# A change to a kernel

A Trainium2 kernel in raw Bass. Each change is traced through the code before it is run; then its result is given, and at the end why.

## The inputs

From the reference program:

~~~python
D_MODEL = 1024
BATCH = 1
SEQ = 2048
DEPTH = 2
CTX_LEN = 256
GRID_W = 64
EPS = 1e-6
N_DIR = 2
W_BRANCH = D_MODEL // 4
D_MIX = 4 * W_BRANCH
ML_HEADS = 4
ML_DH = W_BRANCH // ML_HEADS
ML_CHUNK = 128
DA_HEADS = 4
DA_V = W_BRANCH // DA_HEADS
DA_QK = DA_V // 2
Q_BLOCK = 128
ROPE_BASE = 10000.0
ROPE_AXIS = DA_QK // 2
SSM_HEADS = 4
SSM_P = W_BRANCH // SSM_HEADS
SSM_D_INNER = SSM_HEADS * SSM_P
SSM_GROUPS = 2
SSM_N = 128
SSM_CONV = 3
SSM_CHUNK = 128
SSM_XBC = SSM_D_INNER + 2 * SSM_GROUPS * SSM_N
HG_HEADS = 4
HG_DK = W_BRANCH // HG_HEADS
HG_DV = W_BRANCH // HG_HEADS
HG_CHUNK = 16
D_IN = sum(n for _, n in SEGMENTS)
kernel_name = "hybrid_mlstm_diffattn_ssd_hgrn2_prefix_dit"
F32 = jnp.float32
~~~

The reference program's inputs, by name, type and shape:

~~~text
x: float32 [1, 2048, 1024]
c: float32 [1, 1024]
ctx: float32 [1, 256, 1024]
c_ctx: float32 [1024]
w_mod: float32 [2, 1024, 3072]
b_mod: float32 [2, 3072]
norm_g: float32 [2, 1024]
w_in: float32 [2, 1024, 4632]
w_out: float32 [2, 1024, 1024]
ml_gate_b: float32 [2, 2, 2, 4]
ml_norm_g: float32 [2, 256]
da_lambda: float32 [2, 4, 32]
da_norm_g: float32 [2, 64]
ss_conv_w: float32 [2, 3, 768]
ss_conv_b: float32 [2, 768]
ss_dt_bias: float32 [2, 2, 4]
ss_a_log: float32 [2, 2, 4]
ss_d: float32 [2, 4]
ss_norm_g: float32 [2, 256]
hg_lower: float32 [2, 2, 256]
hg_norm_g: float32 [2, 256]
final_g: float32 [1024]
~~~

## The kernel

This version passes the check below. Parts that the changes do not touch are left out, as marked.

~~~python
from contextlib import ExitStack
import itertools
import math
import numpy as np
import concourse.bass as bass
from concourse import mybir
F32 = mybir.dt.float32
BF16 = mybir.dt.bfloat16
ALU = mybir.AluOpType
ACT = mybir.ActivationFunctionType
AX = mybir.AxisListType
P = 128
# ... lines 13 to 24 left out
LEVELS = 7
# ... lines 26 to 46 left out
ST_ML, ST_HG, ST_SS = 0, 130, 258
def dram_constants():
# ... lines 49 to 51 left out
    tri = np.stack([le, le.T, lt.T, lt], 1)
    mats = np.zeros((P, 2 * LEVELS, P), np.float32)
# ... lines 54 to 93 left out
class Steps:
    def __init__(self, eng, sem):
        self.eng, self.sem, self.n = eng, sem, 0
# ... lines 97 to 100 left out
    def wait(self, n=None):
        self.eng.wait_ge(self.sem, self.n if n is None else n)
# ... lines 103 to 105 left out
    def clear(self):
        self.wait()
        self.eng.sem_clear(self.sem)
# ... lines 109 to 122 left out
    def __init__(self, nc, ins, out, preset=()):
# ... lines 124 to 132 left out
    def sb(self, c, name, shape, dt=F32):
        return c.enter_context(self.nc.sbuf_tensor(f"{self.tag}_{name}", shape, dt))
# ... lines 135 to 148 left out
def modulation(k):
    nc = k.nc
    IN = 2
    NB = 6
    GATE = 4
    with ExitStack() as c:
# ... lines 155 to 169 left out
        with nc.Block() as block:
# ... lines 171 to 209 left out
            def _(act):
# ... lines 211 to 213 left out
                A(t0[:], cc[:], ACT.Exp, scale=-1.0).then_inc(s["sigma_e"], 1)
                act.wait_ge(s["lb_e"], 1)
                A(hd[:, :, :, 2], hd[:, :, :, 1], ACT.Exp).then_inc(s["act_step"], 1)
# ... lines 217 to 254 left out
            def _(pe):
                T = nc.tensor.matmul
# ... lines 257 to 284 left out
def load_block(k, eng, l, i, some):
    for n in some:
        at = 0
        for lo, w in COLUMNS[i % len(COLUMNS)][n % 2]:
            rows = k.x["w_in"][l, (n // 2) * 512:(n // 2 + 1) * 512, lo:lo + w].rearrange("(k p) n -> p k n", p=P)
            eng.dma_start(k.raw[i % 2][n][:, :, at:at + w], rows).then_inc(k.b_in[i % 2], 16)
# ... lines 291 to 293 left out
    before = sum(parts(n) for n in range(i % 2, 3 * len(COLUMNS), 2))
# ... lines 295 to 299 left out
def projection(k, l):
# ... lines 301 to 360 left out
    def at_least(eng, sem, value):
        if value > 0:
            eng.wait_ge(sem, value)
    with ExitStack() as c:
# ... lines 365 to 367 left out
        S = [many(f"S{m}", 4, [P, HK, P]) for m in range(MEMBERS)]
# ... lines 369 to 386 left out
        def produced(eng, q, name):
            eng.wait_ge(s["product"], products(q) + PROD[name])
        def written(eng, q, a, h):
            if (a, h) == (1, 1) and not simple(q):
                eng.wait_ge(s["c22_made"], full(q + 1))
                return
            n = SIMPLE[a][h] if simple(q) else [["A", "E"], ["D", None]][a][h]
            eng.wait_ge(s[f"free_{n}"], made(n, q + 1))
# ... lines 395 to 397 left out
        with nc.Block() as program:
            @program.sync
            def _(sp):
# ... lines 401 to 431 left out
                def store(q):
                    b, t, v, done = block(q), 2 * pair(q), u[q % 2], s[f"st_u{q % 2}"]
                    def both(lo, w, at):
                        sp.dma_start(k.u[t:t + 2, :, lo:lo + w].rearrange("t p n -> p t n"), v[:, :, at:at + w]).then_inc(done, 16)
                    if b == 0:
# ... lines 437 to 440 left out
                        sp.dma_start(k.xbc[t + 1:t + 3, 1:P + 1, 0:xw].rearrange("t p n -> p t n"), v[:, :, 0:xw]).then_inc(done, 16)
                        for a in range(2):
                            if t + a not in (0, CT):
                                sp.dma_start(k.xbc[t + a, P + 1:P + 2, 0:xw], v[0:1, a, 0:xw]).then_inc(done, 16)
                            if t + a not in (CT - 1, NT - 1):
                                sp.dma_start(k.xbc[t + a + 2, 0:1, 0:xw], v[P - 1:P, a, 0:xw]).then_inc(done, 16)
# ... lines 447 to 469 left out
                    if b == 3:
                        for h in range(2):
                            written_half(sp, q, h)
                            sp.dma_start(k.gin[:, t:t + 2, 12 * h:12 * h + 12], v[:, :, 512 * h + 256:512 * h + 268]).then_inc(done, 16)
# ... lines 474 to 532 left out
            def _(gp):
# ... lines 534 to 551 left out
                def convolve(m):
                    g, c, t = jobs[m]
                    v = cx[m % 2]
                    gp.wait_ge(s[f"taps_in{m % 2}"], 16 * sum(3 + new_bias(n) for n in range(m % 2, m + 1, 2)))
# ... lines 556 to 623 left out
            def _(act):
# ... lines 625 to 647 left out
                def gates_of(q):
# ... lines 649 to 668 left out
                    A(sig, sig, ACT.Exp, scale=-1.0).then_inc(s["sig"], 1)
                def conv_gate(m):
# ... lines 671 to 673 left out
                    A(v[:, 1], v[:, 1], ACT.Exp, scale=-1.0).then_inc(s["conv_sig"], 1)
# ... lines 675 to 684 left out
                def between(q):
                    n = of_block(1, q + 1)
                    if block(q) == 1:
                        act.wait_ge(s["lf_key"], n)
                        A(h2[:], h2[:], ACT.Exp, scale=1.0 if l else -1.0).then_inc(s["kk_ready"], 1)
# ... lines 690 to 727 left out
            def _(dve):
# ... lines 729 to 838 left out
                for q in range(N):
# ... lines 840 to 862 left out
                    if not simple(q):
# ... lines 864 to 866 left out
                        V.tensor_tensor(v[:, 1, 512:512 + w], bank["E"][:, 0:w], ff[:, 0:w], ALU.add).then_inc(s["c22_made"], 1)
# ... lines 868 to 879 left out
                    if not simple(q):
                        produced(dve, q, "P3")
                        V.tensor_tensor(v[:, 0, 512:512 + w], bank["E"][:, 0:w], yy[:, 0:w], ALU.add).then_inc(s["free_E"], 1)
# ... lines 883 to 885 left out
class Banks:
# ... lines 887 to 897 left out
    def credit(self, eng):
        for b in self.free:
            eng.sem_inc(self.free[b], 1)
# ... lines 901 to 903 left out
    def done(self, ins, job):
        ins.then_inc(self.full[self.place[job][0]], 1)
    def wait(self, eng, job, n):
        b, i = self.place[job]
        eng.wait_ge(self.full[b], n * self.per[b] + (i + 1))
    def release(self, ins, job):
        ins.then_inc(self.free[self.place[job][0]], 1)
    def sems(self):
        return list(self.full.values()) + list(self.free.values())
def gates(k, l):
    nc = k.nc
    with ExitStack() as c:
# ... lines 916 to 941 left out
        tri = k.sb(c, "tri", [P, 4, P])
# ... lines 943 to 961 left out
        with nc.Block() as block:
# ... lines 963 to 1079 left out
            def _(act):
# ... lines 1081 to 1125 left out
                A(arg[:, 3], arg[:, 2], ACT.Exp).then_inc(s["a_ready"], 1)
# ... lines 1127 to 1133 left out
            def _(pe):
                T = nc.tensor.matmul
# ... lines 1136 to 1202 left out
class Turns:
    def __init__(self, k, c, uses):
        self.k, self.bank, self.nth = k, {}, {}
        self.count = {}
        for job, b in uses:
            self.bank[job] = b
            self.nth[job] = self.count[b] = self.count.get(b, 0) + 1
        self.full = {b: k.sem(c, f"bank{b}_full") for b in self.count}
        self.free = {b: k.sem(c, f"bank{b}_free") for b in self.count}
# ... lines 1212 to 1216 left out
    def done(self, ins, job):
        ins.then_inc(self.full[self.bank[job]], 1)
    def wait(self, eng, job):
        eng.wait_ge(self.full[self.bank[job]], self.nth[job])
    def release(self, ins, job):
        ins.then_inc(self.free[self.bank[job]], 1)
    def freed(self, eng, job):
        eng.wait_ge(self.free[self.bank[job]], self.nth[job])
    def sems(self):
        return list(self.full.values()) + list(self.free.values())
def skew(a, offset, dims):
    return bass.AP(a.tensor, a.offset + offset, [list(a.ap[0])] + dims)
def states(k, l):
# ... lines 1230 to 1232 left out
    TILES = [(0, t) for t in range(ahead)] + BACK
    IN, RING, NLOAD = 4, 4, 5
    ALONG = CT + QG
    with ExitStack() as c:
# ... lines 1237 to 1247 left out
        S = [k.sb(c, f"S{b}", [P, STW]) for b in range(RING)]
        zeros = k.sb(c, "zeros", [P, STW])
        ones = k.sb(c, "ones", [P, 1])
        tri = k.sb(c, "tri", [P, 4, P])
# ... lines 1252 to 1255 left out
        bk = Turns(k, c, [(("sum", n), n % 2) for n in steps] + [(("ml_hg", n), 2 + n % 2) for n in steps]
                   + [(("ss", n), 4 + n % 2) for n in steps])
        h4 = lambda a: a.rearrange("p (h w) -> p h w", h=H)
        def loaded(eng, n):
            eng.wait_ge(s[f"in{n % IN}"], 16 * NLOAD * (n // IN + 1))
        with nc.Block() as block:
            @block.sync
            def _(sp):
                sp.dma_start(tri[:], k.x["c_tri"]).then_inc(s["consts_in"], 16)
# ... lines 1265 to 1302 left out
            def _(dve):
# ... lines 1304 to 1310 left out
                def update(n):
                    old, new, g, d = S[n % RING], S[(n + 1) % RING], gt[n % IN], TILES[n][0]
                    if n == ahead:
                        old = zeros
# ... lines 1315 to 1320 left out
                    for p in range(2):
                        sl = slice(p * 65, p * 65 + 65)
                        a = GC["as"] + 2 * d + p
                        V.scalar_tensor_tensor(new[:, sl], old[:, sl], g[:, a:a + 1], inc[:, sl], ALU.mult, ALU.add)
                        sl = slice(ST_HG + p * 64, ST_HG + p * 64 + 64)
                        ins = V.scalar_tensor_tensor(new[:, sl], old[:, sl], gh[n % 2][:, p:p + 1], inc[:, sl],
                                                     ALU.mult, ALU.add)
                    bk.release(ins, ("ml_hg", n))
                    bk.wait(dve, ("ss", n))
                    inc = bk[("ss", n)]
                    for h in range(H):
                        sl = slice(ST_SS + h * 64, ST_SS + h * 64 + 64)
                        a = GC["ea"] + 4 * d + h
                        ins = V.scalar_tensor_tensor(new[:, sl], old[:, sl], g[:, a:a + 1], inc[:, h * 64:h * 64 + 64],
                                                     ALU.mult, ALU.add)
                    bk.release(ins, ("ss", n))
                    bk.freed(dve, ("ss", n))
# ... lines 1338 to 1345 left out
            def _(act):
                act.preload_act_table_set(TABLES)
                def store(n):
# ... lines 1349 to 1352 left out
                    elif n == ahead and ahead:
# ... lines 1354 to 1357 left out
                for n in steps:
# ... lines 1359 to 1362 left out
                    bk.wait(act, ("sum", n))
# ... lines 1364 to 1366 left out
                    b = bk[("sum", n)]
                    nc.scalar.activation(eh[n % 2][:], b[:, 0:256], ACT.Exp)
                    bk.release(nc.scalar.activation(gh[n % 2][:], b[:, 256:258], ACT.Exp), ("sum", n))
                    bk.freed(act, ("sum", n))
# ... lines 1371 to 1378 left out
            def _(pe):
                T = nc.tensor.matmul
                def sums(n):
                    loaded(pe, n)
                    bk.take(pe, ("sum", n))
                    b, lf = bk[("sum", n)], fi[n % IN]
                    T(b[:, 0:256], tri[:, 2 + TILES[n][0]], lf[:, 0:256], start=True, stop=True)
                    for p in range(2):
                        ins = T(b[:, 256 + p:257 + p], lf[:, p * P:(p + 1) * P], ones[:, 0:1], start=True, stop=True)
                    bk.done(ins, ("sum", n))
                def increments(n):
# ... lines 1390 to 1400 left out
                    bk.done(ins, ("ml_hg", n))
# ... lines 1402 to 1405 left out
                    bk.done(ins, ("ss", n))
# ... lines 1407 to 1414 left out
def mixing(k, l):
    nc = k.nc
    NLOAD = 11
    IN = 3
    STEPS = LEVELS + 1
    HO = {n: OFF[n] - OFF["ss_z"] for n in ("ss_z", "hg_q", "hg_f", "hg_i", "hg_z", "hg_k")}
# ... lines 1421 to 1434 stand in the diff
                uses += [(("S", t), 4), (("sum", t), 6), (("mlarg0", t), 7)]
            if v == 2:
                uses += [(("mlarg1", t), 6), (("ssarg0", t), 7)]
            if v == 3:
                uses += [(("past", t), 4), (("ssarg1", t), 6), (("CB", t), 7)]
            if v == 4:
                uses += [(("own", t), 4), (("incmh", t), 6)]
            if v == 5:
                uses += [(("sspast", t), 6), (("ssown", t), 7)]
            if v == 6:
                uses += [(("incss", t), 6)] + [(("hgT", t + 1), 4)] * (t + 1 < count)
    uses.append((("out", count - 1), 4))
    with ExitStack() as c:
        two = lambda name, shape, dt=F32: [k.sb(c, f"{name}{b}", shape, dt) for b in range(2)]
# ... lines 1449 to 1457 left out
        S = three("S", [P, 2, STW])
        qkT = k.sb(c, "qkT", [P, 4, P])
        bcT = k.sb(c, "bcT", [P, 4, P])
        hqT = two("hqT", [P, 2, P])
        hkT = two("hkT", [P, 2, 2, P])
        ksT = two("ksT", [P, 2, P])
        Pm = two("Pm", [P, H, P])
        sP = two("sP", [P, 2, 2, P])
# ... lines 1466 to 1473 stand in the diff
        Aw = two("Aw", [P, 2, 2, P])
        eh = k.sb(c, "eh", [P, 256])
        kp = k.sb(c, "kp", [P, 256])
# ... lines 1477 to 1486 left out
        rstd = k.sb(c, "rstd", [P, 12])
        zg = k.sb(c, "zg", [P, 3, 256])
        yo = two("yo", [P, 3, 256])
# ... lines 1490 to 1497 stand in the diff
        negb = k.sb(c, "negb", [P, 2, H, P], BF16)
        selb = k.sb(c, "selb", [12, H, P], BF16)
        idb = k.sb(c, "idb", [P, P], BF16)
        s = k.sems(c, "state_in ones_set firsts_in tables_in consts_in memsets small_ready sel_in in0 in1 in2 hgin0 hgin1 hgin2 pe_done dve_done pool_done "
# ... lines 1502 to 1508 stand in the diff
                  (gn[:, 1], k.x["ss_norm_g"][l].unsqueeze(0).to_broadcast([P, 256])),
                  (gn[:, 2], k.x["hg_norm_g"][l].unsqueeze(0).to_broadcast([P, 256])),
                  (dsk[:], k.x["ss_d"][l].unsqueeze(0).to_broadcast([P, H]))]
        h4 = lambda a: a.rearrange("p (h w) -> p h w", h=H)
# ... lines 1513 to 1518 stand in the diff
            @block.sync
            def _(sp):
                def first_loads(t):
                    b, u = t % IN, k.u[t + skipped]
                    sp.dma_start(hg[b][:], u[:, OFF["ss_z"]:UW]).then_inc(s[f"hgin{b}"], 16)
                    if t == 0:
                        for o, i in tables:
# ... lines 1526 to 1547 left out
                for b in range(IN):
                    sp.dma_start(kr[b][3:15], selb[:].rearrange("r h i -> r (h i)").unsqueeze(1).to_broadcast([12, 4, 512])) \
# ... lines 1550 to 1559 left out
            def loaded(eng, t):
                eng.wait_ge(s[f"in{t % IN}"], 16 * NIN * (t // IN + 1))
            def hg_loaded(eng, t):
                eng.wait_ge(s[f"hgin{t % IN}"], 16 * (t // IN + 1))
            @block.gpsimd
            def _(gp):
# ... lines 1566 to 1577 left out
                for b in range(IN):
                    ins = gp.memset(kl[b][0:3], 1.0)
                ins.then_inc(s["memsets"], 1)
                gp.wait_ge(s["consts_in"], 16 * len(consts))
# ... lines 1582 to 1591 stand in the diff
                    bk.freed(gp, ("hgT", t))
                    if t >= 2:
                        bk.wait(gp, ("A", t - 2, 0))
                    G.tensor_tensor(ksT[t % 2][:], hkT[t % 2][:, 0], hkT[t % 2][:, 1], ALU.add).then_inc(s["ks_ready"], 1)
# ... lines 1596 to 1601 left out
                for t in TILES:
                    b = t % IN
                    for v in range(STEPS):
                        if v + 1 < STEPS:
                            xk(t, v + 1)
                        elif t + 1 < count:
                            sum_keys(t + 1)
                        if v == 1:
# ... lines 1610 to 1612 left out
                            g = lambda name: gcol(gt[b], name, 0).unsqueeze(2).to_broadcast([P, H, DH])
                            G.tensor_tensor(h4(kp[:]), h4(qk[b][:, 256:512]), g("wk"), ALU.mult)
                            G.tensor_tensor(h4(xw[:]), h4(xc[b][:, 0:256]), g("ws"), ALU.mult).then_inc(s["kw_ready"], 1)
                        if v == 2:
                            if t:
                                gp.wait_ge(s["yss_ready"], t)
                            G.tensor_tensor(h4(dx[:]), h4(xc[b][:, 0:256]), dsk[:].unsqueeze(2).to_broadcast([P, H, DH]),
                                            ALU.mult).then_inc(s["dx_ready"], 1)
                        if v == 3:
                            bk.freed(gp, ("ssarg0", t))
                            bk.freed(gp, ("ssarg1", t))
                            if t:
                                bk.freed(gp, ("CB", t - 1))
# ... lines 1626 to 1628 left out
                        if v == 5:
# ... lines 1630 to 1634 left out
                            G.tensor_tensor(zg[:, 2], hcol(t, "hg_z"), gn[:, 2], ALU.mult).then_inc(s["zg_ready"], 1)
                            gp.wait_ge(s["zg_ready"], t + 1)
                            gp.sem_inc(s["pool_done"], 1)
                finish(count - 1)
            @block.scalar
            def _(act):
# ... lines 1641 to 1645 left out
                f3 = lambda a: a.rearrange("p a b n -> p (a b n)")
                def drain(job, out, func=ACT.Copy, w=512):
                    bk.wait(act, job)
                    bk.release(A(out, bk[job][:, 0:w], func), job)
                def turned(t):
                    if t >= 2:
                        act.wait_ge(s["Xq_ready"], LEVELS * (t - 1))
                        act.wait_ge(s["Xk_ready"], LEVELS * (t - 1))
                        act.wait_ge(s["Xc_ready"], t - 1)
                        act.wait_ge(s["ks_ready"], t - 1)
# ... lines 1656 to 1673 stand in the diff
                    bk.freed(act, ("out", t))
                    for h in range(H):
                        A(sq[:, 2, h * 64:h * 64 + 64], Y[:, 2, h * 64:h * 64 + 64], ACT.Square, accum_out=ssq[:, 8 + h:9 + h])
                    for g in range(2):
# ... lines 1678 to 1683 left out
                    st.then(A(rstd[:, 4:8].rearrange("p (g r) -> p g r", g=2),
                              ssq[:, 4:6].unsqueeze(2).to_broadcast([P, 2, 2]), ACT.Ln, scale=1.0 / 128, bias=eps[:]))
                    A(rstd[:], rstd[:], ACT.Exp, scale=-0.5).then_inc(s["rstd_ready"], 1)
                def store(t):
                    act.wait_ge(s["y_ready"], t + 1)
                    act.dma_start(k.y[t + skipped, :, 0:256], yo[t % 2][:, 0]).then_inc(s[f"y_stored{t % 2}"], 16)
# ... lines 1690 to 1703 stand in the diff
                            if t:
                                bk.wait(act, ("past", t - 1))
                            drain(("mlT", t), f2(qkT[:]))
                            if t:
                                bk.wait(act, ("sspast", t - 1))
                            drain(("bcT", t), f2(bcT[:]))
                        if v == 1:
                            if t:
                                act.wait_ge(s["kh_ready"], t)
                                bk.freed(act, ("S", t - 1))
                            drain(("sum", t), eh[:], ACT.Exp, w=256)
                            drain(("mlarg0", t), f2(Pm[0][:]), ACT.Exp)
                        if v == 2:
                            drain(("mlarg1", t), f2(Pm[1][:]), ACT.Exp)
                            if t:
                                act.wait_ge(s["Ls_ready"], t)
                            drain(("ssarg0", t), f2(L[0][:]), ACT.Exp)
                            if t:
                                statistics(t - 1)
                        if v == 3:
                            drain(("ssarg1", t), f2(L[1][:]), ACT.Exp)
                        if v == 5 and t:
                            store(t - 1)
                statistics(count - 1)
                store(count - 1)
                for b in range(2):
                    act.wait_ge(s[f"y_stored{b}"], 16 * count)
            @block.vector
            def _(dve):
                V = nc.vector
                st = Steps(dve, s["dve_step"])
                dve.wait_ge(s["firsts_in"], 16 * len(firsts))
                V.tensor_copy(idb[:], k.ident[:])
# ... lines 1737 to 1748 stand in the diff
                    bk.wait(dve, ("A", t, v))
                    if v:
                        bk.freed(dve, ("A", t, v - 1))
                    m = masks[:, v - 1 if v else LEVELS].bitcast(mybir.dt.int32)
                    ins = V.copy_predicated(Aw[t % 2][:], m.unsqueeze(1).unsqueeze(1).to_broadcast([P, 2, 2, P]),
                                            pair(("A", t, v), 256).rearrange("p x (a i) -> p x a i", a=2))
                    bk.release(ins, ("A", t, v))
                def outputs(t):
# ... lines 1757 to 1759 left out
                    bk.release(ins, ("out", t))
                def normalise(t):
                    dve.wait_ge(s["rstd_ready"], t + 1)
                    y12 = Y[:].rearrange("p a (h w) -> p (a h) w", h=H)
                    V.tensor_tensor(y12, y12, rstd[:].unsqueeze(2).to_broadcast([P, 12, DH]), ALU.mult) \
# ... lines 1765 to 1769 left out
                for t in TILES:
                    b = t % IN
                    g = gt[b]
                    for v in range(STEPS):
                        if v + 1 < STEPS:
                            xq(t, v + 1)
# ... lines 1776 to 1784 stand in the diff
                        if v == 1:
                            bk.freed(dve, ("sum", t))
                            V.tensor_tensor(kh[:], hcol(t, "hg_k"), eh[:], ALU.mult).then_inc(s["kh_ready"], 1)
                        if v == 2:
                            bk.wait(dve, ("S", t))
                            for d in range(2):
                                bk.freed(dve, (f"mlarg{d}", t))
                                ins = V.tensor_tensor(sP[d][:], pair(("S", t), 256).rearrange("p x (a i) -> p x a i", a=2),
                                                      Pm[d][:].rearrange("p (a x) i -> p x a i", x=2), ALU.mult)
                                if d == 0:
                                    ins.then_inc(s["sP_ready"], 1)
                            bk.release(ins, ("S", t))
                        if v == 3 and t:
                            normalise(t - 1)
                        if v == 4:
                            loaded(dve, t)
                            bk.wait(dve, ("past", t))
                            for x in range(2):
                                wint = g[:, GC["wint"]:GC["wint"] + 8].rearrange("p (d a x) -> p x a d", d=2, x=2)[:, x]
                                ins = V.tensor_tensor(num[:, :, x].rearrange("p d a w -> p a d w"),
                                                      pair(("past", t), 260)[:, x].rearrange("p (a d w) -> p a d w", a=2, d=2),
                                                      wint.unsqueeze(3).to_broadcast([P, 2, 2, 65]), ALU.mult)
                            bk.release(ins, ("past", t))
                            bk.wait(dve, ("CB", t))
                            dve.wait_ge(s["Ls_ready"], t + 1)
                            ins = V.tensor_tensor(Wt[:].rearrange("p (g r) i -> p g r i", g=2),
                                                  bk["CB", t][:, 0:256].rearrange("p (g i) -> p g i", g=2).unsqueeze(2)
                                                  .to_broadcast([P, 2, 2, P]),
                                                  Ls[:].rearrange("p (g r) i -> p g r i", g=2), ALU.mult)
                            bk.release(ins, ("CB", t))
                        if v == 5:
                            old, new = S[b][:, 0], S[(t + 1) % IN][:, 0]
                            bk.wait(dve, ("incmh", t))
                            m = bk["incmh", t]
                            for p in range(2):
                                sl = slice(p * 65, p * 65 + 65)
# ... lines 1821 to 1827 stand in the diff
                            bk.freed(dve, ("past", t))
                            nd = num[:].rearrange("p d x a w -> p d (x a w)")
                            ins = V.tensor_tensor(nd, pair(("own", t), 260), nd, ALU.add)
                            bk.release(ins, ("own", t))
                            bk.freed(dve, ("own", t))
# ... lines 1833 to 1839 left out
                            st.then(V.tensor_tensor(num[:, :, :, :, 0:64].rearrange("p d x a w -> p (d x a) w"),
                                                    num[:, :, :, :, 0:64].rearrange("p d x a w -> p (d x a) w"),
                                                    den[:].rearrange("p d x a -> p (d x a)").unsqueeze(2)
                                                    .to_broadcast([P, 8, DH]), ALU.mult))
# ... lines 1844 to 1851 left out
                            V.tensor_tensor(h4(hm), h4(hm), mean[:].unsqueeze(2).to_broadcast([P, H, DH]), ALU.subtract) \
                                .then_inc(s["hm_ready"], 1)
                        if v == 6:
                            bk.wait(dve, ("sspast", t))
                            cum = g[:, GC["cum"]:GC["cum"] + 8].unsqueeze(2).to_broadcast([P, 8, DH])
                            ins = V.tensor_tensor(ysum[:].rearrange("p d (h w) -> p (d h) w", h=H),
                                                  bk["sspast", t][:].rearrange("p (n w) -> p n w", w=DH), cum, ALU.mult)
                            bk.release(ins, ("sspast", t))
                            bk.freed(dve, ("sspast", t))
# ... lines 1861 to 1865 left out
                            bk.release(ins, ("ssown", t))
                            bk.freed(dve, ("ssown", t))
                            st.wait()
                            st.then(V.tensor_tensor(yss, yss, ysum[:, 0], ALU.add))
                            V.tensor_tensor(yss, yss, hcol(t, "ss_z"), ALU.mult).then_inc(s["yss_ready"], 1)
                        if v == 7:
                            old, new = S[b][:, 0], S[(t + 1) % IN][:, 0]
                            bk.wait(dve, ("incss", t))
                            for h in range(H):
                                sl = slice(ST_SS + h * 64, ST_SS + h * 64 + 64)
                                a = GC["ea"] + h
                                ins = V.scalar_tensor_tensor(new[:, sl], old[:, sl], g[:, a:a + 1],
                                                             bk["incss", t][:, h * 64:h * 64 + 64], ALU.mult, ALU.add)
                            bk.release(ins, ("incss", t))
                            bk.freed(dve, ("incss", t))
                            dve.sem_inc(s["dve_done"], 1)
                outputs(count - 1)
                normalise(count - 1)
            @block.tensor
            def _(pe):
                T = nc.tensor.matmul
                def turn(job, parts):
# ... lines 1888 to 1890 left out
                    bk.done(ins, job)
                def hg_turn(t):
                    hg_loaded(pe, t)
                    bk.take(pe, ("hgT", t))
                    n = bk.bank["hgT", t]
                    for i in range(2):
                        nc.tensor.transpose(k.bank[n][:, i * P:(i + 1) * P], hcol(t, "hg_q", i * P, P), k.ident[:])
# ... lines 1898 to 1914 stand in the diff
                        pe.wait_ge(s["Xk_ready"], LEVELS * t + v)
                    else:
                        pe.wait_ge(s["ks_ready"], t + 1)
                    bk.take(pe, ("A", t, v))
                    kx, qx = (Xk[v % 2], Xq[v % 2]) if v else (ksT[t % 2], hqT[t % 2])
# ... lines 1920 to 1923 left out
                    bk.done(ins, ("A", t, v))
                def arg(job, q, d, t):
# ... lines 1926 to 1928 left out
                    bk.done(T(bk[job][:], kl[b][:, q], kr[b][:, q], start=False, stop=True), job)
                def hg_out(t):
                    b = t % IN
                    bk.freed(pe, ("A", t, LEVELS))
                    pe.wait_ge(s["Xc_ready"], t + 1)
                    bk.take(pe, ("out", t))
                    for x in range(2):
                        for p in range(2):
                            T(pair(("out", t), 128)[:, x, p * DH:(p + 1) * DH], Aw[t % 2][:, x, p],
                              hcol(t, "hg_i", (2 * p + x) * DH, DH), start=(p == 0), stop=False, skip_group_check=True)
                    for p in range(2):
                        for d in range(2):
                            for x in range(2):
                                ins = T(pair(("out", t), 128)[:, x, p * DH:(p + 1) * DH], Xc[t % 2][hh(x), d, p],
                                        S[b][hh(x), d, ST_HG + p * 64:ST_HG + p * 64 + 64], start=False, stop=(d == 1),
                                        skip_group_check=True)
                    bk.done(ins, ("out", t))
                    bk.wait(pe, ("out", t))
# ... lines 1947 to 1954 stand in the diff
                pe.wait_ge(s["memsets"], 1)
                pe.wait_ge(s["small_ready"], 1)
                pe.wait_ge(s["sel_in"], 16 * IN)
                for t in TILES:
# ... lines 1959 to 1968 stand in the diff
                            loaded(pe, t)
                            turn(("mlT", t), [qk[b][:, i * P:(i + 1) * P] for i in range(4)])
                            turn(("bcT", t), [xc[b][:, 256 + i * P:256 + (i + 1) * P] for i in range(4)])
                        if v == 1:
                            bk.freed(pe, ("mlT", t))
                            bk.take(pe, ("S", t))
                            for p in range(2):
                                for x in range(2):
                                    ins = T(pair(("S", t), 256)[:, x, p * P:(p + 1) * P], qkT[hh(x), 2 + p], qkT[hh(x), p],
# ... lines 1978 to 1984 stand in the diff
                            arg(("mlarg1", t), 1, 1, t)
                            arg(("ssarg0", t), 2, 0, t)
                        if v == 3:
                            bk.take(pe, ("past", t))
                            if t:
                                bk.freed(pe, ("incss", t - 1))
# ... lines 1991 to 1994 left out
                            bk.done(ins, ("past", t))
                            arg(("ssarg1", t), 3, 1, t)
                            bk.freed(pe, ("bcT", t))
# ... lines 1998 to 2000 left out
                            bk.done(ins, ("CB", t))
                        if v == 4:
                            pe.wait_ge(s["kw_ready"], t + 1)
                            pe.wait_ge(s["kh_ready"], t + 1)
                            bk.take(pe, ("incmh", t))
                            m = bk["incmh", t]
                            for h in range(H):
# ... lines 2008 to 2010 left out
                                ins = T(m[o, 130 + (h // 2) * 64:194 + (h // 2) * 64], kh[:, h * DH:(h + 1) * DH],
                                        hcol(t, "hg_i", h * DH, DH), start=True, stop=True)
                            bk.done(ins, ("incmh", t))
                            bk.take(pe, ("own", t))
                            pe.wait_ge(s["sP_ready"], t + 1)
                            bk.freed(pe, ("S", t))
# ... lines 2017 to 2021 left out
                            bk.done(ins, ("own", t))
                        if v == 5:
# ... lines 2024 to 2027 left out
                            bk.done(ins, ("sspast", t))
                            bk.freed(pe, ("CB", t))
# ... lines 2030 to 2033 left out
                            bk.done(ins, ("ssown", t))
                        if v == 6:
                            if t + 1 < count:
# ... lines 2037 to 2041 left out
                            bk.done(ins, ("incss", t))
                hg_out(count - 1)
# ... lines 2044 to 2049 left out
def attention(k, l):
# ... lines 2051 to 2059 left out
    for x, (g, a) in enumerate(halves):
        first.append(len(steps))
        steps += [(x, i) for i in range(len(groups[g][2]))]
        last.append(len(steps) - 1)
# ... lines 2064 to 2082 left out
    for x in range(len(halves)):
        extras[last[x] + 4].append(("sm", x))
        extras[last[x] + 5].append(("sr", x))
        extras[last[x] + 6].append(("ot", x, 0))
        extras[last[x] + 7].append(("ot", x, 1))
    uses, pair = [], itertools.cycle((0, 2))
# ... lines 2089 to 2102 left out
    with ExitStack() as c:
        two = lambda name, shape, dt=F32: [k.sb(c, f"{name}{b}", shape, dt) for b in range(2)]
# ... lines 2105 to 2134 left out
        bk = Turns(k, c, uses)
        with nc.Block() as block:
# ... lines 2137 to 2310 left out
            def _(act):
# ... lines 2312 to 2316 left out
                A(lm[:, 0:2], lm[:, 0:2], ACT.Exp).then_inc(s["lam_exp"], 1)
# ... lines 2318 to 2331 left out
                for i in SLOTS:
# ... lines 2333 to 2361 left out
                    if i - 2 in finish:
# ... lines 2363 to 2366 left out
                        A(ssq[:, 0:n], ssq[:, 0:n], ACT.Exp, scale=-0.5).then_inc(s["rstd_ready"], 1)
            @block.tensor
            def _(pe):
                T = nc.tensor.matmul
# ... lines 2371 to 2487 left out
def output(k, l):
# ... lines 2489 to 2495 left out
    with ExitStack() as c:
# ... lines 2497 to 2518 left out
        def produced(eng, n, name):
            eng.wait_ge(s["product"], 7 * n + PROD[name])
        with nc.Block() as block:
            @block.sync
            def _(sp):
# ... lines 2524 to 2542 left out
                if last:
                    sp.dma_start(fg[:], k.x["final_g"].unsqueeze(0).to_broadcast([P, D])).then_inc(s["gate_in"], 16)
# ... lines 2545 to 2625 left out
            def _(dve):
# ... lines 2627 to 2649 left out
                for n, (ta, tb, kind) in enumerate(PAIRS):
# ... lines 2651 to 2661 left out
                    V.tensor_tensor(o[1][:, hi], quad["E"], ff[:], ALU.add).then_inc(s["c22_made"], 1)
# ... lines 2663 to 2665 left out
                    V.tensor_tensor(o[0][:, lo], quad["A"], gate[:, kind, lo], ALU.mult).then_inc(s["c11_out"], 1)
# ... lines 2667 to 2672 left out
                    V.tensor_tensor(o[0][:, hi], quad["E"], yy[:], ALU.add).then_inc(s["c12_out"], 1)
# ... lines 2674 to 2680 left out
            def _(act):
# ... lines 2682 to 2699 left out
                def store(n, a):
                    t = PAIRS[n][a]
                    act.wait_ge(s["summed"], 2 * n + 2 - a)
                    if last:
                        st.then(A(junk[:], o[a][:], ACT.Square, accum_out=sm[a][:, 0:1]))
                        st.then(A(sm[a][:, 1:2], sm[a][:, 0:1], ACT.Ln, scale=1.0 / D, bias=eps[:]))
                        A(sm[a][:, 2:3], sm[a][:, 1:2], ACT.Exp, scale=-0.5).then_inc(s["normed"], 1)
# ... lines 2707 to 2726 left out
def build(nc, ins, out, phases=None, preset=()):
# ... lines 2728 to 2762 left out
    arrays, ins = {}, {}
    for name, a in [(n, np.ascontiguousarray(inputs[n])) for n in IN_NAMES] + list(dram_constants().items()):
        arrays[f"in_{name}"] = a
        ins[name] = nc.dram_tensor(f"in_{name}", a.shape, mybir.dt.from_np(a.dtype), kind="ExternalInput").ap()
# ... lines 2767 to 2770 left out
~~~

## The check

Each version is built for the chip and then run in the instruction-level simulator with its race detector on. The run must end, and the outputs must be finite and agree with the reference within bounds. A version can fail by a data race, a semaphore race, a deadlock, NaN or inf, wrong values, a read of memory that it has not written, or a refusal by the build. The simulator fills memory that was never written with NaN and refuses most reads of bytes that still belong to an earlier tile.

## Change 1, to the kernel above

~~~diff
--- before.py
+++ after.py
@@ -1421,14 +1421,14 @@
     skipped = CT if l == DEPTH - 1 else 0
     count = NT - skipped
     TILES = range(count)
-    uses = [(("hgT", 0), 4), (("E", 0, 0), 0), (("E", 0, 1), 1)]
+    AHEAD = 5
+    uses = [(("hgT", 0), 4)] + [(("E", 0, j), j % 2) for j in range(AHEAD)]
     for t in TILES:
         for v in range(STEPS):
             uses.append((("A", t, v), 2))
-            if v + 2 < STEPS:
-                uses.append((("E", t, v + 2), v % 2))
-            elif t + 1 < count:
-                uses.append((("E", t + 1, v + 2 - STEPS), v % 2))
+            n, j = divmod(STEPS * t + v + AHEAD, STEPS)
+            if n < count:
+                uses.append((("E", n, j), j % 2))
             if v == 0:
                 uses += [(("out", t - 1), 4)] * (t > 0) + [(("mlT", t), 6), (("bcT", t), 7)]
             if v == 1:
@@ -1466,8 +1466,8 @@
         L = two("L", [P, H, P])
         Ls = k.sb(c, "Ls", [P, H, P])
         Wt = k.sb(c, "Wt", [P, H, P])
-        E = two("E", [P, 2, 2, P])
-        Ec = two("Ec", [P, 2, 2, P])
+        E0 = two("E0", [P, 4, 2, 2, P])
+        E1 = k.sb(c, "E1", [P, 4, 2, 2, P])
         Xc = two("Xc", [P, 2, 2, P])
         Xq = two("Xq", [P, 2, P])
         Xk = two("Xk", [P, 2, P])
@@ -1490,8 +1490,8 @@
         gn = k.sb(c, "gn", [P, 3, 256])
         dsk = k.sb(c, "dsk", [P, H])
         eps = k.sb(c, "eps", [P, 1])
-        tri = k.sb(c, "tri", [P, 4, P])
-        mats = k.sb(c, "mats", [P, 2 * LEVELS, P])
+        tri = k.sb(c, "tri", [P, P])
+        mats = k.sb(c, "mats", [P, 2, STEPS, P])
         masks = k.sb(c, "masks", [P, LEVELS + 1, P])
         neg = k.sb(c, "neg", [P, 2, P])
         self32 = k.sb(c, "sel", [12, H, P])
@@ -1502,7 +1502,8 @@
                       "dve_step act_step pool_step Xq_ready Xk_ready Xc_ready ks_ready sP_ready Ls_ready kw_ready kh_ready "
                       "hm_ready yss_ready rstd_ready zg_ready dx_ready normed y_ready y_stored0 y_stored1")
         bk = Turns(k, c, uses)
-        tables = [(tri[:], k.x["c_tri"]), (mats[:], k.x["c_mats"])]
+        tables = [(mats[:, :, 0], k.x["c_tri"][:, 0:2]), (tri[:], k.x["c_tri"][:, 2])]
+        tables += [(mats[:, d, 1:STEPS], k.x["c_mats"].rearrange("p (v d) n -> p d v n", d=2)[:, d]) for d in range(2)]
         firsts = [(neg[:], k.x["c_neg"]), (self32[:], k.x["c_sel"])]
         consts = [(masks[:], k.x["c_masks"]),
                   (gn[:, 0], k.x["ml_norm_g"][l].unsqueeze(0).to_broadcast([P, 256])),
@@ -1513,6 +1514,10 @@
         gcol = lambda g, name, d: g[:, GC[name] + 4 * d:GC[name] + 4 * d + 4]
         hh = lambda x: slice(64 * x, 64 * x + 64)
         hcol = lambda t, name, o=0, w=256: hg[t % IN][:, HO[name] + o:HO[name] + o + w]
+        level = lambda t, v: E0[t % 2][:, v] if v < 4 else E1[:, v - 4]
+        def levels_made(eng, t, v):
+            for j in (2, 3):
+                bk.freed(eng, ("E", t, v // 4 * 4 + j))
         pair = lambda job, w: k.psum[:, 512 * bk.bank[job]:512 * bk.bank[job] + 1024] \
             .rearrange("p (x n) -> p x n", x=2)[:, :, 0:w]
         with nc.Block() as block:
@@ -1582,10 +1587,12 @@
                 def xk(t, v):
                     if v >= 3:
                         bk.wait(gp, ("A", t, v - 2))
-                    bk.freed(gp, ("E", t, v))
+                    elif t:
+                        bk.wait(gp, ("A", t - 1, STEPS - v))
+                    levels_made(gp, t, v)
                     w = 1 << (v - 1)
                     G.tensor_tensor(skew(Xk[v % 2][:], 0, [[w, 2], [2 * w, P // w], [1, w]]),
-                                    skew(E[v % 2][:], 0, [[256 + w, 2], [2 * w, P // w], [1, w]]),
+                                    skew(level(t, v), 0, [[256 + w, 2], [2 * w, P // w], [1, w]]),
                                     skew(hkT[t % 2][:], 0, [[256 + w, 2], [2 * w, P // w], [1, w]]), ALU.mult) \
                         .then_inc(s["Xk_ready"], 1)
                 def sum_keys(t):
@@ -1656,18 +1663,20 @@
                     bk.wait(act, ("hgT", t))
                     A(f2(hqT[t % 2][:]), bk["hgT", t][:, 0:256], ACT.Copy)
                     bk.release(A(f3(hkT[t % 2][:]), k.bank[bk.bank["hgT", t] + 1][:], ACT.Copy), ("hgT", t))
-                def exps(t, v):
-                    n = LEVELS * t + v
-                    if v == 0:
-                        if t >= 2:
-                            act.wait_ge(s["Xc_ready"], t - 1)
-                            bk.freed(act, ("incmh", t - 2))
-                        drain(("E", t, 0), f3(Ec[t % 2][:]), ACT.Exp)
-                        return
-                    if n > 2:
-                        act.wait_ge(s["Xq_ready"], n - 2)
-                        act.wait_ge(s["Xk_ready"], n - 2)
-                    drain(("E", t, v), f3(E[v % 2][:]), ACT.Exp)
+                def exps(t, j):
+                    d, p = j % 4 // 2, j % 2
+                    if j == 0 and t >= 2:
+                        act.wait_ge(s["Xc_ready"], t - 1)
+                        bk.freed(act, ("incmh", t - 2))
+                        act.wait_ge(s["Xq_ready"], LEVELS * (t - 2) + 3)
+                        act.wait_ge(s["Xk_ready"], LEVELS * (t - 2) + 3)
+                    if j == 4 and t:
+                        act.wait_ge(s["Xq_ready"], LEVELS * t)
+                        act.wait_ge(s["Xk_ready"], LEVELS * t)
+                    job = ("E", t, j)
+                    bk.wait(act, job)
+                    out = E0[t % 2] if j < 4 else E1
+                    bk.release(A(out[:, :, d, p], bk[job].rearrange("p (v n) -> p v n", v=4), ACT.Exp), job)
                 def statistics(t):
                     act.wait_ge(s["hm_ready"], t + 1)
                     act.wait_ge(s["yss_ready"], t + 1)
@@ -1690,14 +1699,13 @@
                     act.dma_start(k.y[t + skipped, :, 512:1024].rearrange("p (a n) -> p a n", a=2), yo[t % 2][:, 1:3]) \
                         .then_inc(s[f"y_stored{t % 2}"], 16)
                 turned(0)
-                exps(0, 0)
-                exps(0, 1)
+                for j in range(AHEAD):
+                    exps(0, j)
                 for t in TILES:
                     for v in range(STEPS):
-                        if v + 2 < STEPS:
-                            exps(t, v + 2)
-                        elif t + 1 < count:
-                            exps(t + 1, v + 2 - STEPS)
+                        n, j = divmod(STEPS * t + v + AHEAD, STEPS)
+                        if n < count:
+                            exps(n, j)
                         if v == 6 and t + 1 < count:
                             turned(t + 1)
                         if v == 0:
@@ -1737,12 +1745,16 @@
                 V.tensor_copy(selb[:], self32[:])
                 V.tensor_copy(negb[:], neg[:].unsqueeze(2).to_broadcast([P, 2, H, P])).then_inc(s["small_ready"], 1)
                 def xq(t, v):
+                    if v == 1:
+                        bk.freed(dve, ("hgT", t))
                     if v >= 3:
                         bk.wait(dve, ("A", t, v - 2))
-                    bk.freed(dve, ("E", t, v))
+                    elif t:
+                        bk.wait(dve, ("A", t - 1, STEPS - v))
+                    levels_made(dve, t, v)
                     w = 1 << (v - 1)
                     V.tensor_tensor(skew(Xq[v % 2][:], w, [[-w, 2], [2 * w, P // w], [1, w]]),
-                                    skew(E[v % 2][:], w, [[256 - w, 2], [2 * w, P // w], [1, w]]),
+                                    skew(level(t, v), w, [[256 - w, 2], [2 * w, P // w], [1, w]]),
                                     skew(hqT[t % 2][:], w, [[-w, 2], [2 * w, P // w], [1, w]]), ALU.mult) \
                         .then_inc(s["Xq_ready"], 1)
                 def keep(t, v):
@@ -1776,9 +1788,9 @@
                         keep(t, v)
                         if v == 0:
                             hg_loaded(dve, t)
-                            bk.freed(dve, ("E", t, 0))
+                            levels_made(dve, t, 0)
                             bk.freed(dve, ("hgT", t))
-                            V.tensor_tensor(Xc[t % 2][:], Ec[t % 2][:], hqT[t % 2][:].unsqueeze(1).to_broadcast([P, 2, 2, P]),
+                            V.tensor_tensor(Xc[t % 2][:], level(t, 0), hqT[t % 2][:].unsqueeze(1).to_broadcast([P, 2, 2, P]),
                                             ALU.mult).then_inc(s["Xc_ready"], 1)
                             if t:
                                 outputs(t - 1)
@@ -1821,7 +1833,7 @@
                                 a = GC["as"] + p
                                 V.scalar_tensor_tensor(new[:, sl], old[:, sl], g[:, a:a + 1], m[:, sl], ALU.mult, ALU.add)
                                 sl = slice(ST_HG + p * 64, ST_HG + p * 64 + 64)
-                                ins = V.scalar_tensor_tensor(new[:, sl], old[:, sl], Ec[t % 2][:, 0, p, P - 1:P], m[:, sl],
+                                ins = V.scalar_tensor_tensor(new[:, sl], old[:, sl], level(t, 0)[:, 0, p, P - 1:P], m[:, sl],
                                                              ALU.mult, ALU.add)
                             bk.release(ins, ("incmh", t))
                             bk.wait(dve, ("own", t))
@@ -1898,17 +1910,13 @@
                     for i in range(4):
                         ins = nc.tensor.transpose(k.bank[n + 1][:, i * P:(i + 1) * P], hcol(t, "hg_k", i * P, P), k.ident[:])
                     bk.done(ins, ("hgT", t))
-                def exponents(t, v):
-                    job = ("E", t, v)
-                    if v == 0:
+                def exponents(t, j):
+                    job, d, p = ("E", t, j), j % 4 // 2, j % 2
+                    if j == 0:
                         hg_loaded(pe, t)
                     bk.take(pe, job)
-                    for d in range(2):
-                        m = mats[:, 2 * (v - 1) + d] if v else tri[:, d]
-                        for p in range(2):
-                            i = 2 * d + p
-                            ins = T(bk[job][:, i * P:(i + 1) * P], hcol(t, "hg_f", i * P, P), m, start=True, stop=True)
-                    bk.done(ins, job)
+                    bk.done(T(bk[job][:], hcol(t, "hg_f", (2 * d + p) * P, P),
+                              mats[:, d, j // 4 * 4:j // 4 * 4 + 4].rearrange("p v n -> p (v n)"), start=True, stop=True), job)
                 def weights(t, v):
                     if v:
                         pe.wait_ge(s["Xq_ready"], LEVELS * t + v)
@@ -1947,8 +1955,8 @@
                     pe.sem_inc(s["pe_done"], 1)
                 hg_turn(0)
                 pe.wait_ge(s["tables_in"], 16 * len(tables))
-                exponents(0, 0)
-                exponents(0, 1)
+                for j in range(AHEAD):
+                    exponents(0, j)
                 pe.wait_ge(s["consts_in"], 16 * len(consts))
                 if skipped:
                     pe.wait_ge(s["state_in"], 16)
@@ -1959,10 +1967,9 @@
                     b = t % IN
                     for v in range(STEPS):
                         weights(t, v)
-                        if v + 2 < STEPS:
-                            exponents(t, v + 2)
-                        elif t + 1 < count:
-                            exponents(t + 1, v + 2 - STEPS)
+                        n, j = divmod(STEPS * t + v + AHEAD, STEPS)
+                        if n < count:
+                            exponents(n, j)
                         if v == 0:
                             if t:
                                 hg_out(t - 1)
@@ -1978,7 +1985,7 @@
                                             start=True, stop=True)
                             bk.done(ins, ("S", t))
                             bk.take(pe, ("sum", t))
-                            ins = T(bk["sum", t][:, 0:256], tri[:, 2], hcol(t, "hg_f"), start=True, stop=True)
+                            ins = T(bk["sum", t][:, 0:256], tri[:], hcol(t, "hg_f"), start=True, stop=True)
                             bk.done(ins, ("sum", t))
                             arg(("mlarg0", t), 0, 0, t)
                         if v == 2:
~~~

### Trace

1. Hunks in order.
- `uses`: AHEAD = 5. The E jobs become (t, j) with j = 0..7 on banks j % 2.
- Buffers: `E`/`Ec` become `E0` (two of [P,4,2,2,P]) and `E1` (one). `tri` shrinks to [P,P] and `mats` becomes [P,2,8,P].
- `tables` has four DMAs on `tables_in`. `level` and `levels_made` are new.
- `xk`, `xq`: new waits on A and on two E jobs, plus `hgT` in `xq`.
- `exps`: new guards, with output [P,4,P] strided by 512.
- Startup and steady loops on ACT and PE run five jobs ahead.
- `Xc` and the state update read `level(t, 0)`.
- `exponents` issues one N=512 matmul per job. The sum uses `tri[:]`.

2. Bank order. Startup uses jobs 0..4 of tile 0 on banks 0,1,0,1,0. Step (0,0) gives divmod(5,8) = (0,5), bank 1. Step (0,3) gives (1,0), bank 0. Step (t,7) gives (t+1,4). STEPS is even, so the banks alternate throughout. PE, ACT and `uses` share the formula and the guard `n < count`. With the last tile t = count-1, v=2 makes job 7 and v=3 makes none. The nth counts agree with the issue order.

3. Is the table layout right? The old index was `2 * (v - 1) + d`, so d varies fastest. `"p (v d) n -> p d v n"` followed by `[:, d]` gives [P,7,P], which matches `mats[:, d, 1:STEPS]`. Slot 0 receives `c_tri[:, 0:2]`, shape [P,2,P], matching `mats[:, :, 0]`. `tri` receives row 2, as the sum used before. Every slot is written, and PE waits `16 * len(tables)` = 64 before its first exponent.

4. Is the matmul legal and equal? The slice of four levels is contiguous, 4*128 = 512 fp32 columns. The output is 2048 bytes, one bank, and the moving limit of 512 holds for every dtype (the Trainium skill, "TensorE: Matmul & The Clock Gate"). The stationary slice is column block 2d+p of `hg_f`, as before. Each group has start and stop both true and accumulates nothing. Output column block v holds level 4*(j//4)+v for (d,p), and `out[:, :, d, p]` with "p (v n)" puts it there. Jobs 0..3 fill (0,0),(0,1),(1,0),(1,1), and so do 4..7.

5. `bk[job].rearrange` lacks the old `[:]`. Is that an object with rearrange? The getter is left out. `k.psum[:, 512 * ...]` addresses every bank as one tensor, so `k.bank` entries are most likely slices of it, which are APs. This remains a small risk.

6. `skew(level(t, v), ...)`: inside a level, the index is d*256 + p*128 + n, so steps 256+w and 256-w remain right. `a.offset` carries v*512 and `a.ap[0]` the larger row. For v=7, w=64: `xk` starts at 3*512 in E1, the second half at 256+64. The last element is 320+128+63 = 511 within the level, in bounds.

7. Do readers see all four jobs? `levels_made(eng, t, v)` waits jobs 2,3 for v<4 and jobs 6,7 otherwise. The one ACT queue is strict FIFO and each bank's release count is cumulative, so job 3 or 7 being released covers the earlier ones. `xq(t,1)` runs at (t,0) and needs job 3, which ACT issues at (t-1,6). `xq(t,4)` runs at (t,3) and needs job 7, issued at (t,2). Both are available without looking forward.

8. Can `E0[t%2]` be overwritten early? `exps(t,0)` for t>=2 waits `Xc_ready` t-1, hence Xc of t-2. It also waits the free of `("incmh", t - 2)`, the last read of column P-1. Xq and Xk at 7(t-2)+3 cover levels 1..3. For t=2 the values are 1, incmh of tile 0, and 3. All readers are covered, and jobs 1..3 follow in the queue.

9. `E1` is single. `exps(1,4)` at (0,7) waits Xq and Xk >= 7, and all seven products of tile 0 are then done. For t=2 it waits 14. Products 4..7 are the only readers. For t=0 no earlier reader exists.

10. The old waits on ("E", t, v) also protected Xq/Xk slots at v=1 and v=2; what replaces them? For v>=3 the wait is A(t,v-2), same parity. For v=1 it is A(t-1,7), slot 1; for v=2 it is A(t-1,6), slot 0. Those are exactly the last readers. For t=0, v=1,2 none exists.

11. Is hqT/hkT ready? `xq` at v=1 gains `bk.freed(dve, ("hgT", t))`. On Pool, `xk` has no such wait, but `sum_keys(t+1)` at (t,7) waits hgT before `xk(t+1,1)`. For tile 0 the call is in left-out lines. The printed loop reaches only t+1 and `weights(0,0)` needs `ks_ready` 1, so the call lies before the loop. Also E(0,3) is released after `turned(0)` on ACT. In fact E(1,3) is issued before `turned(1)`, so only `sum_keys` covers later tiles, and it does.

12. Does rewriting hqT overtake a reader? `turned(t+1)` waits Xq, Xk >= 7t and Xc, ks >= t. PE's A(t-1,0) precedes the transposes of t+1 in PE order, and ACT waits for their full count. Closed.

13. Do Pool's kp and xw lose cover? Before step (t,1), `xk(t,1)` has waited A(t-1,7), which PE issues after incmh(t-1) at v=4 and incss(t-1) at v=6. Matmuls complete in program order, so both reads are over.

14. Is there a cycle at startup? PE's (0,2), (0,3), (0,4) need releases of (0,0), (0,1), (0,2). ACT gives them after `turned(0)`, and none of those ACT jobs waits on DVE or Pool. In the steady state, at (t,7) ACT waits products (t,7), issued by DVE and Pool at step 6. Those need A(t,5), PE step 5, and E(t,7), ACT step 2. At (t,3), the guards of ACT job (t+1,0) wait only on tile t-1, and its full count comes from PE step 3. Nothing points forward.

15. PE now wants hg of tile t at (t-1,3) rather than (t-1,6). The ring is 3 and PE's final use of tile t-3 is `hg_out(t-3)` at (t-2,0), with `pe_done` there; `dve_done` and `pool_done` for t-3 are earlier. The load gate itself is left out. On the printed increments the load can arrive in time. PE's reads of `hg_f` end at (t,2), ahead of that tile's `pe_done`.

16. Space: E and Ec took 8 KiB and E0 with E1 take 24 KiB. `tri` loses 1.5 KiB and `mats` gains 1, so the net is +15.5 KiB per partition. The total cannot be formed from the printed lines, because the persistent buffers are hidden. Space is the least certain point.

17. PSUM: ACT reads banks 0/1 after full, and PE writes after take. E jobs touch neither bank 2 nor 3. The exp writes fp32 to SBUF, and the state scalar `level(t, 0)[:, 0, p, P - 1:P]` is still [P,1]. `tri[:]` serves as a 128-column stationary.

18. Weighing: no fault was found in order, count or value. The riskiest new access is the rewrite of single `E1` by job 4, closed by `act.wait_ge(s["Xq_ready"], LEVELS * t)` and its Xk twin. What remains is unseen SBUF space and the `rearrange` form. The forecast is a pass.

Verdict before the run: it passes the check (chance of passing: 83 in 100).

### Result

The version passed the check. It also gave the right result on a Trainium2 chip.

## Why change 1 passed

A near version failed with a data race:

~~~text
RaceCondition: Single-core race (core 0)
READ(mixing0_hqT1) without proper synchronization with prior op WRITE(mixing0_hqT1) which is Activation instruction #583, but this READ is only synchronized with Activation instructions through #582.
Prior Instruction I-8407 : ACT Activation wait:S[mixing0_bank4_full]>=5 out=[dt.float32@mixing0_hqT1_set:[[256, 128], [1, 256]]] in=[dt.float32@psum_set+2048:[[4096, 128], [1, 256]], 0, 1, 0] func=ActivationFunctionType.Copy 
[cut]
~~~

From that version to this one:

~~~diff
--- before.py
+++ after.py
@@ -1746,4 +1746,6 @@
                 V.tensor_copy(negb[:], neg[:].unsqueeze(2).to_broadcast([P, 2, H, P])).then_inc(s["small_ready"], 1)
                 def xq(t, v):
+                    if v == 1:
+                        bk.freed(dve, ("hgT", t))
                     if v >= 3:
                         bk.wait(dve, ("A", t, v - 2))
~~~

The tightest place is the first level product on VectorE. `xq(t, 1)` reads `hqT[t % 2]` at step (t,0), before the `bk.freed(dve, ("hgT", t))` that guards `Xc`.

Its E wait, through `levels_made`, reaches ("E", t, 3). ScalarE issues that job at (t-1,6), just ahead of `turned(t)` in the same step, so its release says nothing about the copy into `hqT`. In the old kernel the wait was on ("E", t, 1). That exp was issued at (t-1,7), after `turned(t)`, and so covered the copy. Tile 0 is safe either way, because `turned(0)` precedes all its exps.

The added `bk.freed(dve, ("hgT", t))` at `v == 1` closes this, since the release rides on the `hkT` copy, after the `hqT` copy in ScalarE's FIFO. The near version lacks it and fails on `mixing0_hqT1`. Bank 4 jobs are hgT0, S0, past0, own0, hgT1, so `mixing0_bank4_full]>=5` is tile 1's copy, #583. The read reached only #582, likely the exp of ("E", 1, 3). The message does not name the reader; `xq(1, 1)` is the likely one.

The rule, a read on one engine needs a semaphore covering the write on another, comes from the skill's architecture page; the message shows this case. The near version on a chip: not run.

The trace in hindsight. Step 11 decides it: it quotes the new `xq` wait and notes that "E(1,3) is issued before `turned(1)`". It then argues Pool's cover through `sum_keys` and never says that VectorE would be uncovered without the new line. Step 18 names the `E1` rewrite as the riskiest access; that one is closed, but `hqT` had the thinner margin, as the near run shows.

Step 5's guess about `bk[job].rearrange` and step 16's unformed space total are settled by the build. Step 11's tile 0 call and step 15's load gate rested on left-out lines; the pass supports both in the simulator, and the right chip result is consistent with them.

To carry over. When producer jobs are regrouped or issued further ahead, list every buffer that the old wait covered only through its place in the producer's queue, here the `hqT` copy behind ("E", t, 1), and check that each consuming engine still waits for that write.
